# A change to a kernel

A Trainium2 kernel in raw Bass. Each change is traced through the code before it is run; then its result is given, and at the end why.

## The inputs

From the reference program:

~~~python
D_MODEL = 1024
BATCH = 1
SEQ = 256
DEPTH = 1
CTX_LEN = 256
GRID_W = 64
POOL_WINDOWS = (2, 4, 8, 16)
POOL_GROUPS = len(POOL_WINDOWS)
POOL_GROUP_DIM = 128
POOL_WIDTH = POOL_GROUPS * POOL_GROUP_DIM
GLA_HEADS = 4
GLA_DK = D_MODEL // 2
GLA_DV = D_MODEL
GLA_HK = GLA_DK // GLA_HEADS
GLA_HV = GLA_DV // GLA_HEADS
GLA_GATE_RANK = 16
GLA_GATE_NORMALIZER = 16.0
GLA_CHUNK = 64
N_BRANCHES = 2
IN_WIDTHS = (POOL_WIDTH, GLA_DK, GLA_DK, GLA_DV, GLA_DV, N_BRANCHES * D_MODEL, 2 * GLA_GATE_RANK)
IN_SPLITS = tuple(int(s) for s in np.cumsum(IN_WIDTHS)[:-1])
D_IN = int(sum(IN_WIDTHS))
N_GROUPS = 4
EXPERTS_PER_GROUP = 8
N_EXPERTS = N_GROUPS * EXPERTS_PER_GROUP
TOP_K_IN_GROUP = 2
D_EXPERT = D_MODEL // 2
MOD_CHUNKS = 6
EPS = 1e-6
DEPTH_2 = 2
CHUNK = 64
RMS_EPS = 1e-6
DN_WIDTH = D_MODEL // 2
DN_DHEAD = 128
DN_HEADS = DN_WIDTH // DN_DHEAD
DN_CONV = 4
SA_WIDTH = D_MODEL // 4
SA_DHEAD = 64
SA_HEADS = SA_WIDTH // SA_DHEAD
SA_DKV = SA_DHEAD
IDX_HEADS = 4
def setup_inputs(seed=0):
    out = dict(first_inputs(seed))
    for name, value in second_inputs(seed + 1).items():
        if name != "x":
            out[name + "_2"] = value
    return out
def setup_inputs(seed=0):
    import zlib
    import numpy as np
    out = dict(_drawn_inputs(seed))
    spreads = {}
    factors = {'router_grp_b': 8.0,
     'router_exp_b': 4.342,
     'hg_lb_2': 8.0,
     'hg_norm_2': 10.397,
     'gla_onorm_g': 2.914,
     'dn_norm_2': 5.892,
     'g_ffn_post_2': 3.044}
    for name, (base, spread) in spreads.items():
        noise = np.random.default_rng([zlib.crc32(name.encode()), seed]).standard_normal(out[name].shape)
        drawn = base * np.exp(spread * noise) if base else spread * noise
        out[name] = jnp.asarray(drawn.astype(out[name].dtype))
    for name, factor in factors.items():
        out[name] = (out[name] * factor).astype(out[name].dtype)
    return out
~~~

## The kernel

This version passes the check below. Parts that the changes do not touch are left out, as marked.

~~~python
from contextlib import ExitStack
import numpy as np
import concourse.bass as bass
from concourse import mybir
ALU = mybir.AluOpType
ACT = mybir.ActivationFunctionType
F32 = mybir.dt.float32
I32 = mybir.dt.int32
AX = mybir.AxisListType
P = 128
D = 1024
T = 256
KT = D // P
TT = T // P
# ... lines 15 to 24 left out
GH = 4
GDK = 512
# ... lines 27 to 34 left out
DNH = 4
# ... lines 36 to 38 left out
SAD = 64
TOPK = 64
HG = 256
D_FF = 2816
FFT = D_FF // P
FFN_CONV = 3
LAYERS = 2
U0, Q0, K0, V0, G0, GT0, LR0 = 0, 512, 1024, 1536, 2560, 3584, 5632
AQ0, AK0, AV0, AZ0, AB0, BQ0, BK0, BV0, BQI0, BKI0, BWI0, CQ0, CI0 = (
# ... lines 48 to 60 stand in the diff
    r, c = i[:, None], i[None, :]
    same = (r // CH) == (c // CH)
    parts = {
# ... lines 64 to 91 left out
    offs, arrs, at = {}, [], 0
# ... lines 93 to 100 left out
ROWS_B = [("g_mix_pre_2", 8), ("g_mix_post_2", 8), ("g_ffn_pre_2", 8), ("g_ffn_post_2", 8), ("dn_conv_2", 48),
          ("dn_norm_2", 1), ("hg_norm_2", 1), ("hg_lb_2", 2)]
NA = sum(n for _, n in ROWS_A)
NB = sum(n for _, n in ROWS_B)
NC3 = FFN_CONV * 2 * FFT
NC_HEAD = P - NB
LCOLS = NB + NC3
def row_at(rows, name):
    at = 0
    for n, k in rows:
        if n == name:
            return at
        at += k
    raise KeyError(name)
def build(nc, W, out):
    offs, _ = constants()
    ctx = ExitStack()
    with ctx:
# ... lines 119 to 126 left out
        def C(name):
            a, n = offs[name]
            return cst[:, a:a + n]
        ring = sb("ring", [P, 6, SLAB])
        colsA = sb("colsA", [P, NA])
        colsL = sb("colsL", [P, 2, LCOLS])
        logs = sb("logs", [P, 2, 8])
# ... lines 134 to 139 left out
        xT = sb("xT", [P, KT, T])
# ... lines 141 to 154 left out
        PS = ctx.enter_context(nc.psum_tensor("PS", [P, 8, 512], F32))
# ... lines 156 to 170 left out
        out_done = sem("out_done")
        psum_full = sem("psum_full")
        psum_free = [sem(f"psum_free{b}") for b in range(8)]
        idle = sem("idle")
        stages = [psum_full, *psum_free, idle, *ll]
        def S(name):
            if name not in sems:
                stages.append(sem(name))
            return sems[name]
        class Phase:
            def __init__(self, base=0):
                self.units, self.base, self.n, self.layer = [], base, 8 - base, 0
            def bank(self, pe, key):
                u = len(self.units)
                b = self.base + u % self.n
                self.units.append((self.layer, key))
                if u >= self.n:
                    pe.wait_ge(psum_free[b], u // self.n)
                return b
            def read(self, eng, key):
# ... lines 191 to 200 stand in the diff
            def __init__(self, eng, name):
# ... lines 202 to 210 left out
        out_T = out.rearrange("a t d -> (a t) d")
# ... lines 212 to 287 left out
        hT = A3.take(KT, T)
        cat = A3.take(KT, T)
        sc3 = A3.take(KT, T)
        cs = A3.take(12, T)
        sz = A3.take(DNH, T)
        eG = A3.take(DNH, T)
        DT = A3.take(DNH, TT, P)
# ... lines 295 to 314 left out
        cf = X3.take(2, T)
# ... lines 316 to 336 left out
        TK = Area(tok, 120)
        ab = TK.take(TT, 8)
        beta, gt, zt, Gc, eGc, eRc, bG = (TK.take(TT, 4) for _ in range(7))
# ... lines 340 to 343 left out
        gated = A3.view[:, 4096:4096 + FFT * T].rearrange("p (f t) -> p f t", f=FFT)
        gcv = A3.view[:, 10240:10240 + 2048].rearrange("p (b j t) -> p b j t", b=2, j=4)
        fT = A3.view[:, 12288:12288 + 2048].rearrange("p (k t) -> p k t", k=KT)
# ... lines 347 to 353 stand in the diff
        def ffn_tap(j, f):
            at = NB + j * 2 * FFT + f
            return colsL[:, ph3.layer, at:at + 1]
        PARAMS = []
        at = 0
# ... lines 359 to 363 left out
        for l in range(LAYERS):
            at = 0
# ... lines 366 to 421 left out
        where3 = {(n, j): i for i, (n, j, _) in enumerate(SL3)}
        loads3, total3 = [], [0, 0, 0]
        for i, (_, _, parts) in enumerate(SL3):
            total3[i % 3] += 16 * len(parts)
            loads3.append(total3[i % 3])
        last_unit3 = {}
# ... lines 428 to 432 left out
        def _(pe):
            mm = nc.tensor.matmul
            def tiles(ph, key, parts, K, start=0):
                b = ph.bank(pe, key)
                for place, lhsT, rhs in parts:
                    for k in range(K):
                        last = mm(PS[:, b, place] if not isinstance(place, tuple) else PS[place[0], b, place[1]],
                                  lhsT(k), rhs(k), start=(k == 0), stop=(k == K - 1))
                last.then_inc(psum_full, 1)
# ... lines 442 to 448 left out
            nc.tensor.transpose(PS[:, b, 0:16], rowsA[0:16, :], C("ident")[0:16, 0:16]).then_inc(psum_full, 1)
# ... lines 450 to 460 left out
            nc.tensor.transpose(PS[:, b, 0:NA], rowsA[:, :], C("ident")[0:NA, 0:NA]).then_inc(psum_full, 1)
# ... lines 462 to 474 left out
                    last = nc.tensor.transpose(PS[:, 0, f * P:(f + 1) * P], mrow[:, f * P:(f + 1) * P], C("ident"))
# ... lines 476 to 482 left out
            def when_ready(counts, view):
                seen = set()
                def rows(k):
                    if k not in seen:
                        seen.add(k)
                        for name, n in counts(k):
                            pe.wait_ge(S(name), n)
                    return view(k)
                return rows
# ... lines 492 to 506 left out
                nc.tensor.transpose(PS[:, b, l * LCOLS:l * LCOLS + P], rowsB[:, l, :], C("ident"))
# ... lines 508 to 694 left out
                    last = nc.tensor.transpose(PS[:, 4, f * P:(f + 1) * P], hidt[:, f * P:(f + 1) * P], C("ident"))
# ... lines 696 to 740 left out
            half = lambda i: slice(i * T, (i + 1) * T)
            def slab3(name, j=0, k=KT, n=512):
                i = where3[(name, j)]
                pe.wait_ge(ll[i % 3], total3[i % 3] * ph3.layer + loads3[i])
                return ring[:, i % 3, 0:k * n].rearrange("p (k n) -> p k n", k=k)
            def by_feature(w, key, c0, ntile, rhs, K=KT):
# ... lines 747 to 761 stand in the diff
                    last = nc.tensor.transpose(PS[:, b, i * P:(i + 1) * P], v, C("ident"))
                last.then_inc(psum_full, 1)
# ... lines 764 to 782 stand in the diff
                tiles(ph3, "wi", [(slice(t * 4, t * 4 + 4), *by_tok(w, BWI0 - BQI0, 4, t)) for t in range(TT)], KT)
                last_unit3[where3[("bi", 0)]] = "wi"
                for key in (("qi", 0), "ki"):
                    ph3.freed(pe, key)
                at = lambda t: slice(t * P, (t + 1) * P)
# ... lines 788 to 793 left out
                    pairs_by_rows("is", qi, kii, t)
# ... lines 795 to 801 stand in the diff
                w = slab3("cqf")
                by_feature(w, "cq", 0, 2, h)
                by_feature(w, "cf", 256, 2, h)
# ... lines 805 to 824 left out
                at = lambda t: slice(t * P, (t + 1) * P)
# ... lines 826 to 934 left out
                for g in range(2):
                    b = ph3.bank(pe, ("oa", g))
                    first = True
                    for i in range(2):
                        f = 2 * g + i
                        for t in range(TT):
                            mm(PS[:, b, i * T + t * P:i * T + (t + 1) * P], u[:, t, f, :], QK[:, f, t, :], start=first,
                               stop=False, skip_group_check=True)
                            first = False
# ... lines 944 to 971 left out
                pe.wait_ge(S("oa_ready"), due("oa_ready", 1))
                waited = []
                def mixers(k):
                    if k == 6 and not waited:
# ... lines 976 to 1014 stand in the diff
            sp.dma_start(cst[:, 0:early], W["consts"][:, 0:early]).then_inc(consts_in, 16)
            for s, name in enumerate(("ctx", "x")):
                sp.dma_start(xraw[:, s, :, :], W[name][0].rearrange("(t p) d -> p t d", p=P)).then_inc(x_in, 16)
# ... lines 1018 to 1049 left out
            first = {s: (src, k) for s, src, k in expert_weights(0)}
# ... lines 1051 to 1066 left out
            for l in range(LAYERS):
                ph3.layer = l
                for i, (name, j, parts) in enumerate(SL3):
                    if l or i >= 3:
# ... lines 1071 to 1074 left out
                        else:
                            sp.wait_ge(S("down_read"), due("down_read", SL3[before][1] + 1))
                        ph3.layer = l
                    for q, (wn, r0, r1, c0, c1, o) in enumerate(parts):
                        k, n = (r1 - r0) // P, c1 - c0
# ... lines 1080 to 1088 stand in the diff
            link = Chain(act, "act_step")
# ... lines 1090 to 1250 left out
            v2 = lambda v: v.rearrange("p (j t) -> p j t", j=2)
            link = Chain(act, "act_step")
            for l in range(LAYERS):
                ph3.layer = l
                def rs3(view, n, key, width=T):
                    b = ph3.read(act, key)
                    return rsqrt_mean(view, n, PS[:, b, 0:width], b, lambda e: ph3.freed(e, key))
                def rs3_all(view, parts):
                    for i, (n, key) in enumerate(parts):
                        b = ph3.read(act, key)
                        A(view[:, i * 512:(i + 1) * 512], PS[:, b, :], ACT.Ln, scale=1.0 / n, bias=C("eps"))\
                            .then_inc(psum_free[b], 1)
                    for n, key in parts:
                        ph3.freed(act, key)
                    return A(view, view, ACT.Exp, scale=-0.5)
# ... lines 1266 to 1281 stand in the diff
                b = ph3.read(act, "bv")
                A(vtk, PS[:, b, 0:TT * SAD].rearrange("p (t n) -> p t n", t=TT), ACT.Copy).then_inc(psum_free[b], 1)
# ... lines 1284 to 1289 left out
                for t in range(TT):
                    for par in range(2):
                        if t:
                            act.wait_ge(S("relu_used"), due("relu_used", par + 1))
# ... lines 1294 to 1317 stand in the diff
                b = ph3.read(act, "ci")
                A(cit, PS[:, b, :].rearrange("p (t n) -> p t n", t=TT), ACT.Copy).then_inc(psum_free[b], 1)
# ... lines 1320 to 1348 left out
                A(sc3[:, 0:4, :], cat[:, 0:4, :], ACT.Square).then_inc(S("oa_squares"), 1)
                rs3_all(fT[:, 0:4, :].rearrange("p k t -> p (k t)"), [(P, ("oam", g)) for g in range(2)])\
                    .then_inc(S("oam_ready"), 1)
                evac("oc", cat[:, 6:8, :])
# ... lines 1353 to 1379 stand in the diff
# ... lines 1380 to 1390 left out
            V.tensor_tensor(sqb[:, :, T:2 * T], xT[:, :, :], xT[:, :, :], ALU.mult).then_inc(S("squares"), 1)
# ... lines 1392 to 1688 left out
            v2 = lambda v: v.rearrange("p (j t) -> p j t", j=2)
# ... lines 1690 to 1709 stand in the diff
                per_head = lambda v: v.rearrange("p t h -> p h t").unsqueeze(3).broadcast_to([P, DNH, TT, P])
                V.tensor_copy(gx, per_head(gt)).then_inc(S("gx_ready"), 1)
                V.tensor_copy(bx, per_head(beta)).then_inc(S("gx_ready"), 1)
# ... lines 1713 to 1762 left out
                conv_tiles(1, "ak")
# ... lines 1764 to 1774 stand in the diff
                link(V.tensor_copy(Gc, G4[:, 0]))
                V.tensor_tensor(eRc, G4[:, 1], Gc, ALU.subtract).then_inc(psum_free[b], 1)
                ph3.freed(dve, "G")
                dve.sem_inc(S("Gc_ready"), 1)
                for g in range(2):
                    b = ph3.read(dve, ("Gb", g))
                    for i in range(2):
                        for t in range(TT):
                            o = (2 * i + t) * P
# ... lines 1784 to 1792 stand in the diff
                for g in range(2):
# ... lines 1794 to 1808 left out
                dve.sem_inc(S("MT_ready"), 1)
# ... lines 1810 to 1827 left out
                    V.tensor_tensor(kd[:, t], p3, h3(eRc[:, t]), ALU.mult).then_inc(S("kvb_ready"), 1)
                    V.tensor_tensor(kb[:, t], p3, h3(bG[:, t]), ALU.mult).then_inc(psum_free[b], 1)
                    ph3.freed(dve, ("kt", t))
                    dve.sem_inc(S("kvb_ready"), 1)
# ... lines 1832 to 1836 left out
                    dve.sem_inc(S("kvb_ready"), 1)
# ... lines 1838 to 1853 left out
                for lv in range(1, 6):
# ... lines 1855 to 1860 left out
                    for g in range(2):
                        if lv < 5:
                            ph3.freed(dve, ("XZ", lv, g))
# ... lines 1864 to 1870 stand in the diff
                link(ins)
# ... lines 1872 to 1882 left out
                V.tensor_scalar(args[:, 0:2, 0, :], args[:, 0:2, 0, :], 0.0, None, ALU.min).then_inc(S("hg_args"), 1)
# ... lines 1884 to 1939 left out
                ins.then_inc(S("Sh_ready"), 1)
                dve.wait_ge(S("oam_ready"), due("oam_ready", 1))
                link(V.scalar_tensor_tensor(cat[:, 0:4, :], cat[:, 0:4, :], cl("dn_norm_2"), fT[:, 0:4, :], ALU.mult, ALU.mult))
                V.tensor_tensor(cat[:, 0:4, :], cat[:, 0:4, :], sz, ALU.mult).then_inc(S("oa_ready"), 1)
# ... lines 1944 to 1965 stand in the diff
                        .then_inc(S("gated"), 1)
                for j in range(FFT // 2):
                    if j >= 2:
                        dve.wait_ge(S("gated"), due("gated", j - 1))
                    for v in range(2):
                        b = ph3.read(dve, ("up", j, v))
                        conv([gcv[:, j % 2, 2 * v + i, :] for i in range(2)], [PS[:, b, i * T:(i + 1) * T] for i in range(2)],
                             [[ffn_tap(q_, FFT * v + 2 * j + i) for q_ in range(FFN_CONV)] for i in range(2)])[-1]\
                            .then_inc(psum_free[b], 1)
                        ph3.freed(dve, ("up", j, v))
# ... lines 1976 to 1986 stand in the diff
# ... lines 1987 to 2026 left out
                nc.gpsimd.tensor_tensor(eR, eR, kc, ALU.mult).then_inc(S("kdec_ready"), 1)
# ... lines 2028 to 2051 left out
~~~

## The check

Each version is built for the chip and then run in the instruction-level simulator with its race detector on. The run must end, and the outputs must be finite and agree with the reference within bounds. A version can fail by a data race, a semaphore race, a deadlock, NaN or inf, wrong values, a read of memory that it has not written, or a refusal by the build. The simulator fills memory that was never written with NaN and refuses most reads of bytes that still belong to an earlier tile. The race detector takes semaphore waits and drains, with what follows from them, as order. Queue order serves between TensorE's matmuls and transposes, except in the row-tile case below; on another engine it does not order a compute instruction's write after an earlier compute instruction's read, whatever the distance. It also counts as data races, when nothing orders them, two engines on one PSUM bank and 32-partition quadrant, reads included; two matmuls from different row tiles of one tiling mode into one bank and quadrant; and two Pool instructions in which different Q7 cores both read or both write the same 16 partitions, the cores being counted from each operand's start partition. A wait on an engine's compute instruction covers its earlier compute instructions. Most reads of SBUF or PSUM bytes last written under another tensor's name are refused, padding included.

## Change 1, to the kernel above

~~~diff
--- before.py
+++ after.py
@@ -48,13 +48,16 @@
     0, 512, 1024, 1536, 2048, 2056, 2312, 2376, 2440, 2696, 2760, 2764, 3276)
 SLAB = 4096
 PER_LAYER = {
-    "AT_ready": 2, "B_ready": 12, "DT_arg": 2, "DT_exp": 1, "Gc_ready": 1, "MT_ready": 1, "Sh_ready": 1, "X0T_ready": 2,
-    "alog_exp": 1, "beta_ready": 1, "conv_ready": 2, "down_read": 5, "eGc_ready": 2, "fg_ready": 1, "g_ready": 1,
-    "gated": 11, "gelu_ready": 11, "gx_ready": 2, "h_ready3": 16, "hg_args": 1, "hg_exp": 3, "kdec_ready": 1,
-    "kvb_ready": 6, "l2_ready": 1, "lf_ready": 1, "oa_ready": 1, "oa_squares": 1, "oam_ready": 2, "oc_ready": 1,
+    "decay_exps": 4,
+    "qkv_steps": 3,
+    "dt_steps": 3,
+    "AT_ready": 2, "B_ready": 12, "DT_arg": 2, "Gc_ready": 1, "MT_ready": 1, "Sh_ready": 1, "X0T_ready": 2,
+    "conv_ready": 2, "down_read": 4, "down_first": 4, "first_copied": 4, "fg_ready": 1, "g_ready": 1,
+    "gated": 11, "gelu_ready": 11, "gx_ready": 2, "h_ready3": 32, "hg_args": 1, "hg_exp": 3, "kdec_ready": 1,
+    "kvb_ready": 6, "oa_ready": 1, "oa_squares": 1, "oam_ready": 2, "oc_ready": 1,
     "oc_squares": 1, "p_arg": 2, "p_exp": 2, "p_ready": 2, "qdec2_ready": 1, "qdec_ready": 1, "qk_levels": 2,
-    "qk_normed": 2, "qk_squares": 1, "relu_used": 4, "rs_ready": 4, "softplus": 1, "sq_f": 8, "sq_x2": 4, "v_silu": 1,
-    "x_new": 4, "zt_ready": 1,
+    "qk_normed": 2, "relu_used": 4, "rs_ready": 8, "sq_f": 12, "sq_x2": 8, "summed": 4,
+    "x_new": 8, "zt_ready": 1,
 }
 def constants():
     i = np.arange(P)
@@ -191,10 +194,14 @@
                 u = self.units.index((self.layer, key))
                 eng.wait_ge(psum_full, u + 1)
                 return self.base + u % self.n
+            def place(self, key):
+                return self.base + self.units.index((self.layer, key)) % self.n
             def freed(self, eng, key):
                 u = self.units.index((self.layer, key))
                 eng.wait_ge(psum_free[self.base + u % self.n], u // self.n + 1)
         ph1, ph2, ph3 = Phase(1), Phase(4), Phase()
+        def th(t):
+            return slice(t * P, (t + 1) * P)
         def due(name, n=1):
             return PER_LAYER[name] * ph3.layer + n
         class Chain:
@@ -347,7 +354,7 @@
         fsq = A3.view[:, 14336:14336 + 2048].rearrange("p (k t) -> p k t", k=KT)
         rs = A3.view[:, 16384:16384 + 256]
         rsb = A3.view[:, 14336:14336 + 2048]
-        outt = fT.rearrange("p k t -> p (k t)").rearrange("p (t d) -> p t d", t=TT)
+        outt = sc3.rearrange("p k t -> p (k t)").rearrange("p (t d) -> p t d", t=TT)
         def cl(name, j=0, n=1):
             a = row_at(ROWS_B, name) + j
             return colsL[:, ph3.layer, a:a + n]
@@ -747,15 +754,15 @@
                 for g in range(0, ntile, 2):
                     tiles(ph3, (key, g // 2), [(half(i), lambda k, f=g + i: w[:, k, c0 + f * P:c0 + (f + 1) * P], rhs)
                                                for i in range(2)], K)
-            def square_sums(key, src, waits):
-                b = ph3.bank(pe, key)
+            def half_sums(b, n, src, t, ready):
                 for k in range(KT):
-                    if k in waits:
-                        waits[k]()
-                    last = mm(PS[:, b, half(0)], C("ones"), src[:, k, :], start=(k == 0), stop=(k == KT - 1))
-                last.then_inc(psum_full, 1)
-            def stage(name, n=1):
-                return lambda: pe.wait_ge(S(name), due(name, n))
+                    for name, count in ready(k):
+                        pe.wait_ge(S(name), count)
+                    last = mm(PS[:, b, n * P:(n + 1) * P], C("ones"), src[:, k, th(t)], start=(k == 0), stop=(k == KT - 1))
+                last.then_inc(S("summed") if n else psum_full, 1)
+            def when_new(name, first, per=4):
+                counts = [due(name, first + k // per) for k in range(KT)]
+                return lambda k: ((name, counts[k]),) if k % per == 0 else ()
             def turn(key, parts):
                 b = ph3.bank(pe, key)
                 for i, v in enumerate(parts):
@@ -764,19 +771,57 @@
             for l in range(LAYERS):
                 ph3.layer = l
                 h = lambda k: hT[:, k, :]
-                square_sums("ms0", sc3, {0: stage("sq_x2", -1), 4: stage("sq_x2", 0)} if l else {})
+                if l == 0:
+                    b = ph3.bank(pe, "ms0")
+                    for k in range(KT):
+                        last = mm(PS[:, b, half(0)], C("ones"), sc3[:, k, :], start=(k == 0), stop=(k == KT - 1))
+                    last.then_inc(psum_full, 1)
                 w = slab3("b", n=BQI0 - AB0)
                 def by_tok(w, c0, n, t):
                     return (lambda k: hT[:, k, t * P:(t + 1) * P], lambda k: w[:, k, c0:c0 + n])
-                first = when_ready(lambda k: (("h_ready3", due("h_ready3", k + 1)),), h)
-                tiles(ph3, "ab", [(slice(t * 8, t * 8 + 8), lambda k, t=t: first(k)[:, t * P:(t + 1) * P],
-                                   lambda k: w[:, k, 0:8]) for t in range(TT)], KT)
-                by_feature(w, "bq", BQ0 - AB0, 2, h)
-                twice = lambda w, c0: [((slice(i * 64, i * 64 + 64), half(0)), lambda k: w[:, k, c0:c0 + 64], h)
-                                       for i in range(2)]
-                tiles(ph3, "bk", twice(w, BK0 - AB0), KT)
-                tiles(ph3, "bv", [(slice(t * SAD, (t + 1) * SAD), *by_tok(w, BV0 - AB0, SAD, t)) for t in range(TT)], KT)
-                last_unit3[where3[("b", 0)]] = "bv"
+                def twice(w, c0):
+                    return [((slice(i * 64, i * 64 + 64), half(0)), lambda k: w[:, k, c0:c0 + 64], h) for i in range(2)]
+                ready = [when_ready(lambda k, t=t: (("h_ready3", due("h_ready3", KT * t + k + 1)),),
+                                    lambda k, t=t: hT[:, k, th(t)]) for t in range(TT)]
+                def token_part(b, c0, n, o, t, last_part):
+                    for k in range(KT):
+                        last = mm(PS[:, b, o + t * n:o + (t + 1) * n], ready[t](k), w[:, k, c0:c0 + n], start=(k == 0),
+                                  stop=(k == KT - 1))
+                    if last_part:
+                        last.then_inc(psum_full, 1)
+                def bq_part(b, t):
+                    for i in range(2):
+                        c0 = BQ0 - AB0 + i * P
+                        for k in range(KT):
+                            last = mm(PS[:, b, i * T + t * P:i * T + (t + 1) * P], w[:, k, c0:c0 + P], ready[t](k),
+                                      start=(k == 0), stop=(k == KT - 1))
+                    if t:
+                        last.then_inc(psum_full, 1)
+                def bk_part(b, t):
+                    for i in range(2):
+                        c0 = BK0 - AB0
+                        for k in range(KT):
+                            last = mm(PS[i * 64:i * 64 + 64, b, th(t)], w[:, k, c0:c0 + 64], ready[t](k),
+                                      start=(k == 0), stop=(k == KT - 1))
+                    if t:
+                        last.then_inc(psum_full, 1)
+                b_ab = ph3.bank(pe, "ab")
+                token_part(b_ab, 0, 8, 0, 0, False)
+                if l:
+                    tail_sums[0]()
+                b_bq = ph3.bank(pe, ("bq", 0))
+                bq_part(b_bq, 0)
+                b_bv = ph3.bank(pe, "bv")
+                token_part(b_bv, BV0 - AB0, SAD, 0, 0, False)
+                if l:
+                    tail_sums[1]()
+                b_bk = ph3.bank(pe, "bk")
+                bk_part(b_bk, 0)
+                token_part(b_ab, 0, 8, 0, 1, True)
+                bq_part(b_bq, 1)
+                token_part(b_bv, BV0 - AB0, SAD, 0, 1, True)
+                bk_part(b_bk, 1)
+                last_unit3[where3[("b", 0)]] = "bk"
                 w = slab3("bi", n=CQ0 - BQI0)
                 by_feature(w, "qi", 0, 2, h)
                 tiles(ph3, "ki", twice(w, BKI0 - BQI0), KT)
@@ -795,7 +840,7 @@
                 for name in ("aq", "ak", "av"):
                     by_feature(slab3(name), name, 0, 4, h)
                     last_unit3[where3[(name, 0)]] = (name, 1)
-                pe.wait_ge(S("qk_squares"), due("qk_squares", 1))
+                pe.wait_ge(S("qkv_steps"), due("qkv_steps", 1))
                 for g in range(4):
                     tiles(ph3, ("l2", g), [(half(i), lambda k: C("ones"), lambda k, f=2 * g + i: sc3[:, f, :])
                                            for i in range(2)], 1)
@@ -976,39 +1021,102 @@
                         pe.wait_ge(S("oc_ready"), due("oc_ready", 1))
                         waited.append(k)
                     return cat[:, k, :]
+                def out_unit(t, j, between=None):
+                    w = slab3("out", j)
+                    b = ph3.bank(pe, ("out", t, j))
+                    for i in range(4):
+                        if i == 2 and between:
+                            between()
+                        for k in range(KT):
+                            last = mm(PS[:, b, th(i)], w[:, k, th(i)], mixers(k)[:, th(t)], start=(k == 0),
+                                      stop=(k == KT - 1))
+                    last.then_inc(psum_full, 1)
+                out_unit(0, 0)
+                out_unit(0, 1)
+                bs = ph3.bank(pe, ("middle_sums", 0))
+                out_unit(1, 0, lambda: half_sums(bs, 0, fsq, 0, when_new("sq_f", 1)))
+                out_unit(1, 1, lambda: half_sums(bs, 1, sc3, 0, when_new("sq_x2", 1)))
+                bs1 = ph3.bank(pe, ("middle_sums", 1))
                 for j in range(2):
-                    by_feature(slab3("out", j), ("out", j), 0, 4, mixers)
-                    last_unit3[where3[("out", j)]] = (("out", j), 1)
-                square_sums("ms1", fsq, {2 * g: stage("sq_f", g + 1) for g in range(4)})
-                square_sums("ms2", sc3, {0: stage("sq_x2"), 4: stage("sq_x2", 2)})
-                second = when_ready(lambda k: (("h_ready3", due("h_ready3", KT + k + 1)),), h)
+                    last_unit3[where3[("out", j)]] = ("out", 1, j)
+                second = [when_ready(lambda k, t=t: (("h_ready3", due("h_ready3", (2 + t) * KT + k + 1)),),
+                                     lambda k, t=t: hT[:, k, th(t)]) for t in range(TT)]
+                def up_slab(j):
+                    slab3("up", j)
+                    return ring[:, where3[("up", j)] % 3, :].rearrange("p (v k n) -> p v k n", v=2, k=KT)
+                def up_part(b, j, v, t):
+                    w2 = up_slab(j)
+                    for i in range(2):
+                        for k in range(KT):
+                            last = mm(PS[:, b, i * T + t * P:i * T + (t + 1) * P], w2[:, v, k, th(i)], second[t](k),
+                                      start=(k == 0), stop=(k == KT - 1))
+                    if t:
+                        last.then_inc(psum_full, 1)
+                early = []
+                for j in range(2):
+                    for v in range(2):
+                        early.append((ph3.bank(pe, ("up", j, v)), j, v))
+                        up_part(*early[-1], 0)
+                        if (j, v) == (0, 0):
+                            half_sums(bs1, 0, fsq, 1, when_new("sq_f", 3))
+                        elif (j, v) == (1, 0):
+                            half_sums(bs1, 1, sc3, 1, when_new("sq_x2", 3))
+                for b, j, v in early:
+                    up_part(b, j, v, 1)
+                for j in range(2, FFT // 2):
+                    w2 = up_slab(j)
+                    for v in range(2):
+                        tiles(ph3, ("up", j, v), [(half(i), lambda k, i=i: w2[:, v, k, i * P:(i + 1) * P], h)
+                                                  for i in range(2)], KT)
                 for j in range(FFT // 2):
-                    w = slab3("up", j)
-                    w2 = ring[:, where3[("up", j)] % 3, :].rearrange("p (v k n) -> p v k n", v=2, k=KT)
-                    for v in range(2):
-                        tiles(ph3, ("up", j, v), [(half(i), lambda k, i=i: w2[:, v, k, i * P:(i + 1) * P], second)
-                                                  for i in range(2)], KT)
                     last_unit3[where3[("up", j)]] = ("up", j, 1)
+                bt = ph3.bank(pe, ("end_sums", 0))
+                if l + 1 == LAYERS:
+                    b_out = [ph3.bank(pe, ("xo", 0, g)) for g in range(2)]
                 banks = [ph3.bank(pe, ("down", g)) for g in range(4)]
-                for j in range(0, FFT, 4):
-                    kk_ = min(4, FFT - j)
-                    w = slab3("down", j // 4, kk_, D)
-                    pe.wait_ge(S("gated"), due("gated", min(j + 4, FFT) // 2))
+                for j in range(0, 16, 4):
+                    w = slab3("down", j // 4, 4, D)
+                    pe.wait_ge(S("gated"), due("gated", (j + 4) // 2))
                     for f in range(KT):
-                        for k in range(kk_):
+                        for k in range(4):
                             last = mm(PS[:, banks[f // 2], half(f % 2)], w[:, k, f * P:(f + 1) * P], gated[:, j + k, :],
-                                      start=(f % 2 == 0 and j + k == 0), stop=(f % 2 == 1 and j + k == FFT - 1),
-                                      skip_group_check=True)
-                            if j + k == FFT - 1 and f % 2 == 1:
-                                last.then_inc(psum_full, 1)
-                    if j + 4 < FFT:
-                        last.then_inc(S("down_read"), 1)
-                last_unit3[where3[("down", (FFT - 1) // 4)]] = ("down", 3)
-                square_sums("ms3", fsq, {2 * g: stage("sq_f", g + 5) for g in range(4)})
-            for t in range(TT):
-                for g in range(2):
-                    pe.wait_ge(S("x_new"), due("x_new", 3 + g))
-                    turn(("xo", t, g), [xT[:, 4 * g + k, t * P:(t + 1) * P] for k in range(4)])
+                                      start=(f % 2 == 0 and j + k == 0), stop=False, skip_group_check=True)
+                    last.then_inc(S("down_read"), 1)
+                rest = [(slab3("down", k // 4, min(4, FFT - 4 * (k // 4)), D), k) for k in range(16, FFT)]
+                pe.wait_ge(S("gated"), due("gated", FFT // 2))
+                def down_part(f, t):
+                    for w, k in rest:
+                        last = mm(PS[:, banks[f // 2], (f % 2) * T + t * P:(f % 2) * T + (t + 1) * P],
+                                  w[:, k % 4, th(f)], gated[:, k, th(t)], start=False, stop=(k == FFT - 1),
+                                  skip_group_check=True)
+                    if f % 2:
+                        last.then_inc(psum_full if t else S("down_first"), 1)
+                def out_turned(t, g, b):
+                    pe.wait_ge(S("x_new"), due("x_new", 5 + 2 * t + g))
+                    for k in range(4):
+                        last = nc.tensor.transpose(PS[:, b, th(k)], xT[:, 4 * g + k, th(t)], C("ident"))
+                    last.then_inc(psum_full, 1)
+                for f in range(KT):
+                    down_part(f, 0)
+                bt1 = ph3.bank(pe, ("end_sums", 1))
+                for f in range(KT):
+                    if f % 2 == 0:
+                        pe.wait_ge(S("first_copied"), due("first_copied", f // 2 + 1))
+                    down_part(f, 1)
+                    if f == 1:
+                        half_sums(bt, 0, fsq, 0, when_new("sq_f", 5, 2))
+                    if f == 5 and l + 1 < LAYERS:
+                        half_sums(bt, 1, sc3, 0, when_new("sq_x2", 5))
+                    if f == 6 and l + 1 == LAYERS:
+                        for g in range(2):
+                            out_turned(0, g, b_out[g])
+                for j in (4, 5):
+                    last_unit3[where3[("down", j)]] = ("down", 3)
+                tail_sums = [lambda b=bt1, r=when_new("sq_f", 9, 2): half_sums(b, 0, fsq, 1, r),
+                             lambda b=bt1, r=when_new("sq_x2", 7): half_sums(b, 1, sc3, 1, r)]
+            tail_sums[0]()
+            for g in range(2):
+                out_turned(1, g, ph3.bank(pe, ("xo", 1, g)))
         @block.sync
         def _(sp):
             early = offs["one"][0] + 1
@@ -1080,9 +1188,10 @@
                         base = q * k * n if len(parts) > 1 else 0
                         sp.dma_start(ring[:, i % 3, base:base + k * n].rearrange("p (k n) -> p k n", k=k),
                                      lw(wn, l, r0, r1, c0, c1)).then_inc(ll[i % 3], 16)
-            sp.wait_ge(S("out_copied"), 4)
-            sp.dma_start(out_T.rearrange("(t p) d -> p t d", p=P), outt).then_inc(out_done, 16)
-            sp.wait_ge(out_done, 16)
+            for t in range(TT):
+                sp.wait_ge(S("out_copied"), 2 * t + 2)
+                sp.dma_start(out_T[t * P:(t + 1) * P, :], outt[:, t, :]).then_inc(out_done, 16)
+            sp.wait_ge(out_done, 32)
         @block.scalar
         def _(act):
             A = nc.scalar.activation
@@ -1266,16 +1375,20 @@
                 def evac(key, dst, fn=ACT.Copy, **kw):
                     b = ph3.read(act, key)
                     A(dst, v2(PS[:, b, :]), fn, **kw).then_inc(psum_free[b], 1)
-                rs3(rs, D, "ms0").then_inc(S("rs_ready"), 1)
+                if l == 0:
+                    b = ph3.read(act, "ms0")
+                    link(A(rs, PS[:, b, 0:T], ACT.Ln, scale=1.0 / D, bias=C("eps")))
+                    A(rs, rs, ACT.Exp, scale=-0.5).then_inc(S("rs0_ready"), 1)
+                    act.sem_inc(psum_free[b], 1)
                 b = ph3.read(act, "ab")
                 A(ab, PS[:, b, 0:16].rearrange("p (t n) -> p t n", t=TT), ACT.Copy).then_inc(psum_free[b], 1)
                 ph3.freed(act, "ab")
-                A(beta, ab[:, :, 0:4], ACT.Sigmoid).then_inc(S("beta_ready"), 1)
+                A(beta, ab[:, :, 0:4], ACT.Sigmoid).then_inc(S("dt_steps"), 1)
                 log_exp_table()
                 act.wait_ge(S("zt_ready"), due("zt_ready", 1))
-                A(logs[:, l, 0:4], logs[:, l, 0:4], ACT.Exp).then_inc(S("alog_exp"), 1)
+                A(logs[:, l, 0:4], logs[:, l, 0:4], ACT.Exp).then_inc(S("dt_steps"), 1)
                 link(A(eRc, eRc, ACT.Exp))
-                A(eRc, eRc, ACT.Ln, bias=C("one")).then_inc(S("softplus"), 1)
+                A(eRc, eRc, ACT.Ln, bias=C("one")).then_inc(S("dt_steps"), 1)
                 evac(("bq", 0), qb)
                 b = ph3.read(act, "bk")
                 A(kbb, PS[:, b, 0:T], ACT.Copy).then_inc(psum_free[b], 1)
@@ -1294,24 +1407,24 @@
                         evac(("is", t, par), relu[:, par], ACT.Relu)
                 act.wait_ge(S("conv_ready"), due("conv_ready", 1))
                 link(A(cs[:, 0:8, :], cs[:, 0:8, :], ACT.Silu))
-                A(sc3[:, :, :], cs[:, 0:8, :], ACT.Square).then_inc(S("qk_squares"), 1)
+                A(sc3[:, :, :], cs[:, 0:8, :], ACT.Square).then_inc(S("qkv_steps"), 1)
                 act.wait_ge(S("conv_ready"), due("conv_ready", 2))
-                A(cs[:, 8:12, :], cs[:, 8:12, :], ACT.Silu).then_inc(S("v_silu"), 1)
+                A(cs[:, 8:12, :], cs[:, 8:12, :], ACT.Silu).then_inc(S("qkv_steps"), 1)
                 log_exp_table()
-                rs3_all(rsb, [(1.0, ("l2", g)) for g in range(4)]).then_inc(S("l2_ready"), 1)
+                rs3_all(rsb, [(1.0, ("l2", g)) for g in range(4)]).then_inc(S("qkv_steps"), 1)
                 evac(("cq", 0), cq, ACT.Silu)
                 evac(("cf", 0), cf, ACT.Sigmoid)
                 log_exp_table()
                 act.wait_ge(S("Gc_ready"), due("Gc_ready", 1))
-                A(eGc, Gc, ACT.Exp).then_inc(S("eGc_ready"), 1)
-                A(eRc, eRc, ACT.Exp).then_inc(S("eGc_ready"), 1)
+                A(eGc, Gc, ACT.Exp).then_inc(S("decay_exps"), 1)
+                A(eRc, eRc, ACT.Exp).then_inc(S("decay_exps"), 1)
                 act.wait_ge(S("DT_arg"), due("DT_arg", 2))
-                A(DT, DT, ACT.Exp).then_inc(S("DT_exp"), 1)
+                A(DT, DT, ACT.Exp).then_inc(S("decay_exps"), 1)
                 for g in range(2):
                     b = ph3.read(act, ("Gb", g))
                     A(eG[:, 2 * g:2 * g + 2, :], v2(PS[:, b, :]), ACT.Exp).then_inc(psum_free[b], 1)
                 act.wait_ge(S("fg_ready"), due("fg_ready", 1))
-                A(cf, cf, ACT.Ln).then_inc(S("lf_ready"), 1)
+                A(cf, cf, ACT.Ln).then_inc(S("decay_exps"), 1)
                 for t in range(TT):
                     act.wait_ge(S("p_arg"), due("p_arg", t + 1))
                     A(pr[:, t], pr[:, t], ACT.Exp, scale=SAD ** -0.5).then_inc(S("p_exp"), 1)
@@ -1353,27 +1466,69 @@
                 ph3.freed(act, "oc")
                 A(sc3[:, 6:8, :], cat[:, 6:8, :], ACT.Square).then_inc(S("oc_squares"), 1)
                 rs3(fT[:, 4:6, :].rearrange("p k t -> p (k t)"), 64, "ocm", 512).then_inc(S("oam_ready"), 1)
-                def squares(key):
-                    for g in range(4):
-                        b = ph3.read(act, key(g))
-                        A(fsq[:, 2 * g:2 * g + 2, :], v2(PS[:, b, :]), ACT.Square).then_inc(S("sq_f"), 1)
-                squares(lambda g: (("out", g // 2), g % 2))
-                rs3(rs, D, "ms1").then_inc(S("rs_ready"), 1)
-                def squares_of_x(n):
+                def squares_of(key, t, parts):
+                    b = ph3.read(act, key)
+                    A(fsq[:, parts, th(t)], PS[:, b, :].rearrange("p (k c) -> p k c", c=P), ACT.Square)\
+                        .then_inc(S("sq_f"), 1)
+                def squares_of_down(g, t):
+                    if t:
+                        b = ph3.read(act, ("down", g))
+                        src = v2(PS[:, b, :])[:, :, th(t)]
+                    else:
+                        act.wait_ge(S("first_copied"), due("first_copied", g + 1))
+                        src = fT[:, 2 * g:2 * g + 2, th(0)]
+                    A(fsq[:, 2 * g:2 * g + 2, th(t)], src, ACT.Square).then_inc(S("sq_f"), 1)
+                def squares_of_x(n, t):
                     for i in range(2):
-                        act.wait_ge(S("x_new"), due("x_new", n + i + 1))
-                        A(sc3[:, 4 * i:4 * i + 4, :], xT[:, 4 * i:4 * i + 4, :], ACT.Square).then_inc(S("sq_x2"), 1)
-                squares_of_x(0)
-                rs3(rs, D, "ms2").then_inc(S("rs_ready"), 1)
+                        act.wait_ge(S("x_new"), due("x_new", n + i))
+                        A(sc3[:, 4 * i:4 * i + 4, th(t)], xT[:, 4 * i:4 * i + 4, th(t)], ACT.Square)\
+                            .then_inc(S("sq_x2"), 1)
+                def half_root(key, n, t, summed=0):
+                    if n == 0:
+                        b = ph3.read(act, (key, t))
+                    else:
+                        act.wait_ge(S("summed"), due("summed", summed))
+                        b = ph3.place((key, t))
+                    ins = A(rs[:, th(t)], PS[:, b, th(n)], ACT.Ln, scale=1.0 / D, bias=C("eps"))
+                    if n:
+                        ins.then_inc(psum_free[b], 1)
+                        ph3.freed(act, (key, t))
+                    else:
+                        link(ins)
+                    A(rs[:, th(t)], rs[:, th(t)], ACT.Exp, scale=-0.5).then_inc(S("rs_ready"), 1)
+                for j in range(2):
+                    squares_of(("out", 0, j), 0, slice(4 * j, 4 * j + 4))
+                half_root("middle_sums", 0, 0)
+                squares_of_x(1, 0)
+                squares_of(("out", 1, 0), 1, slice(0, 4))
+                half_root("middle_sums", 1, 0, 1)
+                squares_of(("out", 1, 1), 1, slice(4, 8))
+                half_root("middle_sums", 0, 1)
+                squares_of_x(3, 1)
+                half_root("middle_sums", 1, 1, 2)
                 nc.scalar.preload_act_table_set("gelu_apprx_tanh_and_others")
                 for j in range(FFT // 2):
                     ph3.freed(act, ("up", j, 0))
                     A(gcv[:, j % 2, 0:2, :], gcv[:, j % 2, 0:2, :], ACT.Gelu_apprx_tanh).then_inc(S("gelu_ready"), 1)
                 log_exp_table()
-                squares(lambda g: ("down", g))
-                rs3(rs, D, "ms3").then_inc(S("rs_ready"), 1)
+                for g in range(4):
+                    squares_of_down(g, 0)
+                half_root("end_sums", 0, 0)
                 if l + 1 < LAYERS:
-                    squares_of_x(2)
+                    squares_of_x(5, 0)
+                    half_root("end_sums", 1, 0, 3)
+                else:
+                    b = ph3.read(act, ("xo", 0, 1))
+                    A(outt[:, 0, 512:1024], PS[:, b, :], ACT.Copy).then_inc(S("out_copied"), 1)
+                for g in range(4):
+                    squares_of_down(g, 1)
+                half_root("end_sums", 0, 1)
+                if l + 1 < LAYERS:
+                    squares_of_x(7, 1)
+                    half_root("end_sums", 1, 1, 4)
+                else:
+                    b = ph3.read(act, ("xo", 1, 1))
+                    A(outt[:, 1, 512:1024], PS[:, b, :], ACT.Copy).then_inc(S("out_copied"), 1)
         @block.vector
         def _(dve):
             V = nc.vector
@@ -1690,20 +1845,23 @@
             link = Chain(dve, "vec_step")
             for l in range(LAYERS):
                 ph3.layer = l
-                def norm(n, name):
-                    dve.wait_ge(S("rs_ready"), due("rs_ready", n))
+                def norm(name, t, at):
+                    a = row_at(ROWS_B, name)
                     for k in range(KT):
-                        V.scalar_tensor_tensor(hT[:, k, :], xT[:, k, :], cl(name, k), rs, ALU.mult, ALU.mult)\
-                            .then_inc(S("h_ready3"), 1)
-                norm(1, "g_mix_pre_2")
-                dve.wait_ge(S("beta_ready"), due("beta_ready", 1))
+                        V.scalar_tensor_tensor(hT[:, k, th(t)], xT[:, k, th(t)], colsL[:, at, a + k:a + k + 1], rs[:, th(t)],
+                                               ALU.mult, ALU.mult).then_inc(S("h_ready3"), 1)
+                if l == 0:
+                    dve.wait_ge(S("rs0_ready"), 1)
+                    for t in range(TT):
+                        norm("g_mix_pre_2", t, 0)
+                dve.wait_ge(S("dt_steps"), due("dt_steps", 1))
                 bc = lambda v: v.unsqueeze(1).broadcast_to([P, TT, 4])
                 link(V.tensor_tensor(zt, ab[:, :, 4:8], bc(logs[:, l, 4:8]), ALU.add))
                 V.scalar_tensor_tensor(eRc, zt, -1.0, zt, ALU.mult, ALU.min).then_inc(S("zt_ready"), 1)
                 link(V.tensor_scalar(zt, zt, 0.0, None, ALU.max))
-                dve.wait_ge(S("softplus"), due("softplus", 1))
+                dve.wait_ge(S("dt_steps"), due("dt_steps", 3))
                 link(V.tensor_tensor(zt, zt, eRc, ALU.add))
-                dve.wait_ge(S("alog_exp"), due("alog_exp", 1))
+                dve.wait_ge(S("dt_steps"), due("dt_steps", 2))
                 link(V.tensor_tensor(zt, zt, bc(logs[:, l, 0:4]), ALU.mult))
                 V.tensor_scalar(gt, zt, -1.0, None, ALU.mult).then_inc(S("g_ready"), 1)
                 dve.wait_ge(S("g_ready"), due("g_ready", 1))
@@ -1764,11 +1922,11 @@
                 dve.sem_inc(S("conv_ready"), 1)
                 conv_tiles(2, "av")
                 dve.sem_inc(S("conv_ready"), 1)
-                dve.wait_ge(S("l2_ready"), due("l2_ready", 1))
+                dve.wait_ge(S("qkv_steps"), due("qkv_steps", 3))
                 rq = rsb.rearrange("p (h t) -> p h t", h=8)
                 V.scalar_tensor_tensor(cs[:, 0:4, :], cs[:, 0:4, :], float(P ** -0.5), rq[:, 0:4, :], ALU.mult, ALU.mult)\
                     .then_inc(S("qk_normed"), 1)
-                dve.wait_ge(S("v_silu"), due("v_silu", 1))
+                dve.wait_ge(S("qkv_steps"), due("qkv_steps", 2))
                 V.tensor_tensor(cs[:, 4:8, :], cs[:, 4:8, :], rq[:, 4:8, :], ALU.mult).then_inc(S("qk_normed"), 1)
                 b = ph3.read(dve, "G")
                 G4 = PS[:, b, 0:16].rearrange("p (i t h) -> p i t h", i=2, t=TT)
@@ -1784,9 +1942,9 @@
                             ins = V.tensor_scalar(DT[:, 2 * g + i, t, :], PS[:, b, o:o + P], Gc[:, t, 2 * g + i:2 * g + i + 1],
                                                   0.0, ALU.subtract, ALU.min)
                     ins.then_inc(S("DT_arg"), 1)
-                dve.wait_ge(S("eGc_ready"), due("eGc_ready", 2))
+                dve.wait_ge(S("decay_exps"), due("decay_exps", 2))
                 link(V.tensor_tensor(bG, beta, eGc, ALU.mult))
-                dve.wait_ge(S("DT_exp"), due("DT_exp", 1))
+                dve.wait_ge(S("decay_exps"), due("decay_exps", 3))
                 f4 = lambda v: v.rearrange("p h t c -> p (h t) c")
                 link(V.tensor_tensor(f4(DT), f4(DT), C("incl").unsqueeze(1).broadcast_to([P, 8, P]), ALU.mult))
                 z4 = lambda v, g: v[:, 2 * g:2 * g + 2].rearrange("p h t c -> p (h t c)")
@@ -1864,7 +2022,7 @@
                         ph3.freed(dve, ("ZX", lv, g))
                     if lv == 1:
                         soften(1)
-                dve.wait_ge(S("lf_ready"), due("lf_ready", 1))
+                dve.wait_ge(S("decay_exps"), due("decay_exps", 4))
                 ph3.freed(dve, "ob")
                 for i in range(2):
                     ins = V.tensor_tensor_scan(Bc[:, i, :], C("reset")[:, T:2 * T], cf[:, i, :], 0.0, ALU.mult, ALU.add)
@@ -1944,22 +2102,24 @@
                 dve.wait_ge(S("oam_ready"), due("oam_ready", 2))
                 link(V.scalar_tensor_tensor(cat[:, 6:8, :], cat[:, 6:8, :], cl("hg_norm_2"), fT[:, 4:6, :], ALU.mult, ALU.mult))
                 V.tensor_tensor(cat[:, 6:8, :], cat[:, 6:8, :], cg, ALU.mult).then_inc(S("oc_ready"), 1)
-                def add_normed(n, name, key):
+                def add_normed(n, name, t, src, frees):
                     dve.wait_ge(S("rs_ready"), due("rs_ready", n))
                     for i in range(2):
                         for k in range(4 * i, 4 * i + 4):
-                            b = ph3.read(dve, key(k // 2))
-                            ins = V.scalar_tensor_tensor(fT[:, k, :], PS[:, b, (k % 2) * T:(k % 2 + 1) * T], cl(name, k), rs,
-                                                         ALU.mult, ALU.mult)
-                            if k % 2:
-                                ins.then_inc(psum_free[b], 1)
-                        ph3.freed(dve, key(2 * i))
-                        ph3.freed(dve, key(2 * i + 1))
-                        V.tensor_tensor(xT[:, 4 * i:4 * i + 4, :], xT[:, 4 * i:4 * i + 4, :], fT[:, 4 * i:4 * i + 4, :], ALU.add)\
-                            .then_inc(S("x_new"), 1)
-                add_normed(2, "g_mix_post_2", lambda g: (("out", g // 2), g % 2))
-                dve.wait_ge(S("x_new"), due("x_new", 2))
-                norm(3, "g_ffn_pre_2")
+                            ins = V.scalar_tensor_tensor(fT[:, k, th(t)], src(k), cl(name, k), rs[:, th(t)], ALU.mult, ALU.mult)
+                            if frees(k):
+                                ins.then_inc(psum_free[ph3.place(frees(k))], 1)
+                                ph3.freed(dve, frees(k))
+                        if not frees(4 * i + 3):
+                            link(ins)
+                        V.tensor_tensor(xT[:, 4 * i:4 * i + 4, th(t)], xT[:, 4 * i:4 * i + 4, th(t)],
+                                        fT[:, 4 * i:4 * i + 4, th(t)], ALU.add).then_inc(S("x_new"), 1)
+                for t in range(TT):
+                    add_normed(2 * t + 1, "g_mix_post_2", t, lambda k: PS[:, ph3.place(("out", t, k // 4)), th(k % 4)],
+                               lambda k: ("out", t, k // 4) if k % 4 == 3 else None)
+                    dve.wait_ge(S("x_new"), due("x_new", 2 * t + 2))
+                    dve.wait_ge(S("rs_ready"), due("rs_ready", 2 * t + 2))
+                    norm("g_ffn_pre_2", t, l)
                 def gate(j):
                     dve.wait_ge(S("gelu_ready"), due("gelu_ready", j + 1))
                     V.tensor_tensor(gated[:, 2 * j:2 * j + 2, :], gcv[:, j % 2, 0:2, :], gcv[:, j % 2, 2:4, :], ALU.mult)\
@@ -1976,11 +2136,26 @@
                     if j:
                         gate(j - 1)
                 gate(FFT // 2 - 1)
-                add_normed(4, "g_ffn_post_2", lambda g: ("down", g))
-            for t in range(TT):
-                for g in range(2):
-                    b = ph3.read(dve, ("xo", t, g))
-                    V.tensor_copy(outt[:, t, g * 512:(g + 1) * 512], PS[:, b, :]).then_inc(S("out_copied"), 1)
+                per = 2 if l + 1 < LAYERS else 1
+                for g in range(4):
+                    dve.wait_ge(S("down_first"), due("down_first", g + 1))
+                    V.tensor_copy(fT[:, 2 * g:2 * g + 2, th(0)], v2(PS[:, ph3.place(("down", g)), :])[:, :, th(0)])\
+                        .then_inc(S("first_copied"), 1)
+                def down_second(k):
+                    at = (k % 2) * T + P
+                    return PS[:, ph3.place(("down", k // 2)), at:at + P]
+                for t in range(TT):
+                    if t == 0:
+                        dve.wait_ge(S("first_copied"), due("first_copied", 4))
+                    add_normed(5 + per * t, "g_ffn_post_2", t, down_second if t else lambda k: fT[:, k, th(0)],
+                               lambda k: ("down", k // 2) if t and k % 2 else None)
+                    if l + 1 < LAYERS:
+                        dve.wait_ge(S("x_new"), due("x_new", 2 * t + 6))
+                        dve.wait_ge(S("rs_ready"), due("rs_ready", 2 * t + 6))
+                        norm("g_mix_pre_2", t, l + 1)
+                    else:
+                        b = ph3.read(dve, ("xo", t, 0))
+                        V.tensor_copy(outt[:, t, 0:512], PS[:, b, :]).then_inc(S("out_copied"), 1)
         @block.gpsimd
         def _(pool):
             def reset_stages(engines):
~~~

### Trace

**Step 1. Hunks in order.**
- PER_LAYER: merged counters (decay_exps 4, qkv_steps 3, dt_steps 3), h_ready3 32, rs_ready 8, sq_f 12, sq_x2 8, x_new 8, down_read 4, new down_first 4, first_copied 4, summed 4.
- Phase gains `place`, which gives a bank without a wait; `th(t)` is added.
- `outt` moves from fT to sc3.
- PE: `half_sums`, `when_new` and `tail_sums` replace `square_sums`. ab/bq/bv/bk are split by token half.
- PE: `qk_squares` becomes `qkv_steps`.
- PE: out, middle sums, up, down, end sums and xo are re-ordered by token half.
- SP: the store becomes two DMAs.
- ACT: rs0, merged counters, `squares_of`, `squares_of_down`, `half_root`, and ACT copies of xo with g=1.
- DVE: `norm(name, t, at)`, merged waits, half-token `add_normed`, the first_copied copies, and the next layer's norm at the end of the loop.

**Step 2. Merged counters.** dt_steps is raised only by ACT: Sigmoid 1, alog Exp 2, Ln 3. DVE waits 1, 3, 2. qkv_steps is 1 for the squares, 2 for v and 3 for l2, with waits 1, 3, 2. decay_exps is 1 and 2 for eGc and eRc, 3 for DT, 4 for cf, with waits 2, 3, 4. Each has one strict-FIFO producer, so every wait names one increment. Uses of the old names in left-out lines cannot be seen.

**Step 3. h_ready3, rs_ready, sq_f, sq_x2, x_new.** Layer 0: the first norms give h_ready3 1..16, the FFN norms 17..32, the next layer's norms 33..48. PE waits `KT * t + k + 1` and `(2 + t) * KT + k + 1`, and 33 is due in layer 1. rs_ready: middle 1..4 in the order (0,0), (1,0), (0,1), (1,1); DVE waits 1, 2, 3, 4. End: 5..8 in layer 0, 5 and 6 in the last layer, where `per` is 1. sq_f is 2+2 in the middle and 4+4 at the end, 12 in all. x_new is 1..8. All counts agree.

**Step 4. Layer start.** For l=0, `link(A(rs, ... Ln` completes before Exp, and `act.sem_inc(psum_free[b], 1)` follows the linked read. In layer 1, bank ab is taken and its t=0 part runs with no increment, then `tail_sums[0]` raises psum_full for end_sums 1, the unit registered just before ab. Then ab, bq, bv and bk complete in registration order. Each split group finishes all its K steps before the next `start=True` in that bank, so the zero-region clearing that the Trainium skill's PSUM page describes destroys no open sum.

**Step 5. Middle sums.** Units are out00, out01, ms0, out10, out11, ms1, up00, up01, up10, up11. psum_full increments: out00, out01, then ms0 from `between` inside out10, then out10 and out11; ms1 after up00's uncounted t=0 part; then up00..up11. Registration and completion match. Does PE's n=1 write collide with ACT's read of the n=0 half of the same bank? PE waits sq_x2 from `squares_of_x`, issued on ACT after the linked Ln. That wait separates them.

**Step 6. rs overwritten while DVE still reads it?** `half_root(..., 1, 0)` follows `act.wait_ge(S("x_new"), due("x_new", n + i))` with i=1, which covers the eight scaled reads. The (1,1) case and the end cases have the same wait, at 4, 6 and 8.

**Step 7. Down, first half.** At j=0, f=0, k=0 `start` clears the bank's bits, and f=1 overwrites where they are clear. The k=16..21 parts accumulate with start False. `down_part(f, 0)` raises down_first, DVE copies bank g and raises first_copied, and PE waits `first_copied` g+1 before re-entering that bank. The in-place scaling of fT follows rs_ready 5, which follows ACT's squares of fT. `link(ins)` orders the add. No conflict is found here.

**Step 8. End sums: does psum_full count match registration order?** `bt = ph3.bank(pe, ("end_sums", 0))` is registered before `banks = [ph3.bank(pe, ("down", g)) for g in range(4)]`. In layer 0, let end_sums 0 be unit U; down 0..3 are U+1..U+4. All U earlier units have counted. Increments:
- `down_part(1, 1)` executes `last.then_inc(psum_full if t else ...)`: psum_full becomes U+1.
- Only then `if f == 1: half_sums(bt, 0, fsq, 0, ...)` runs: psum_full becomes U+2.

ACT's `half_root("end_sums", 0, 0)` calls `ph3.read`, which is `eng.wait_ge(psum_full, u + 1)`, here U+1. Down 0's completion meets it, not the sums'.

**Step 9. Does another wait order that read?** Before it ACT waits first_copied 1..4 and issues four squares. PE's `half_sums` waits sq_f 5..8, raised by those squares, so PE runs after ACT's squares, just when ACT may read. Nothing makes ACT wait for U+2. `A(rs[:, th(t)], PS[:, b, th(n)], ACT.Ln` reads columns 0:128 of bank U%8 while eight matmuls write them. The link comes after the read and protects nothing. This is an unordered PE write and ACT read of the same bytes and bank, in layer 0 on any schedule. Timing favours the overlap too: down 0's second half needs only first_copied 1, while the last sums need sq_f 8.

**Step 10. The last layer.** Units are e0=U, x00=U+1, x01=U+2, d0..d3=U+3..U+6, e1=U+7. ACT's read of e0 has the same early wait. `ph3.read(dve, ("xo", 0, 0))` waits only U+2, met by d0 and e0, while x00 is written after f=6. That is a second early read.

**Step 11. Final bank takes.** `ph3.bank(pe, ("xo", 1, 0))` is unit U+8, on e0's bank, and waits `psum_free[b]` at (U+8)//8, which includes e0's release. In the last layer only `half_root("end_sums", 0, ...)` runs; with n=0 it takes the `link(ins)` arm and never raises psum_free. The xo copies raise only `out_copied`. PE would therefore stop there for ever. This comes at the end of layer 1, well after step 9.

**Step 12. Remaining places.** `outt` over sc3: PE's last sc3 sums precede the up outputs and DVE's chain. SP waits 2 and 4 on `out_copied`, but DVE and ACT both raise it, so 2 should be one increment from each; ACT's second copy needs rs for t=1, which does not by itself hold DVE. This is minor next to the findings above.

**Step 13. Weighing.** Two faults stand. The psum_full mismatch at end_sums 0 is in layer 0 and present on every schedule. The missing psum_free release hangs PE at the very end of layer 1. The race should be met first: the detector is expected to report the PE write against ACT's Ln read in the end_sums bank. The hang is the alternative only if races are reported after the run ends.

Verdict before the run: it fails with a data race (chance of passing: 3 in 100).

### Result

The version failed with a data race.

~~~text
PsumBankConflict: PSUM bank conflict (core 0): Activation READ(PS) and the earlier PE WRITE(PS) both use PSUM bank 5, partitions 0-31, and nothing orders them: the earlier instruction is PE instruction #3612 and engine Activation is only synchronized with PE instructions through #3611.
Prior Instruction I-3270 :  PE Matmult wait:S[sq_f]>=5 out=[dt.float32@PS_set+2560:[[4096, 128], [1, 128]]] in=[dt.float32@arena_set+14336:[[22100, 128], [1, 128]], dt.float32@cst_set+128:[[3046, 128], [1, 128]]] start_tensor_calc=True stop_tensor_calc=False tile_size=(128, 128) tile_position=(0, 0) 
Current Instruction I-5941 : ACT Activation wait:S[psum_full]>=134 out=[dt.float32@arena_set+16384:[[22100, 128], [1, 128]]] in=[dt.float32@PS_set+2560:[[4096, 128], [1, 128]], dt.float32@cst_set+256:[[3046, 128], [1, 1]], 0.0009765625, 0] func=ActivationFunctionType.Ln  update:S[act_step]++1
~~~

## Trying a fix

Steps 8 and 9: ACT's wait psum_full>=134 makes end_sums 0 unit 133, bank 5; PE #3611 supplies 134 and the sums begin at #3612. Completions must follow registration; steps 10 and 11 need the same for xo, plus an end_sums 0 release.

~~~diff
--- before.py
+++ after.py
@@ -1072,7 +1072,8 @@
                     last_unit3[where3[("up", j)]] = ("up", j, 1)
                 bt = ph3.bank(pe, ("end_sums", 0))
+                banks = [ph3.bank(pe, ("down", g)) for g in range(3)]
                 if l + 1 == LAYERS:
                     b_out = [ph3.bank(pe, ("xo", 0, g)) for g in range(2)]
-                banks = [ph3.bank(pe, ("down", g)) for g in range(4)]
+                banks.append(ph3.bank(pe, ("down", 3)))
                 for j in range(0, 16, 4):
                     w = slab3("down", j // 4, 4, D)
@@ -1104,5 +1105,5 @@
                         pe.wait_ge(S("first_copied"), due("first_copied", f // 2 + 1))
                     down_part(f, 1)
-                    if f == 1:
+                    if f == 0:
                         half_sums(bt, 0, fsq, 0, when_new("sq_f", 5, 2))
                     if f == 5 and l + 1 < LAYERS:
@@ -1519,4 +1520,5 @@
                     half_root("end_sums", 1, 0, 3)
                 else:
+                    act.sem_inc(psum_free[ph3.place(("end_sums", 0))], 1)
                     b = ph3.read(act, ("xo", 0, 1))
                     A(outt[:, 0, 512:1024], PS[:, b, :], ACT.Copy).then_inc(S("out_copied"), 1)
~~~

Completion now follows registration: end_sums 0, down 0 to 2, both early xo units in the last layer, down 3, end_sums 1. The final xo takes reuse the banks of end_sums 0, released after its linked Ln, and down 0, released by DVE. The earlier sums wait for sq_f 8, which needs only the first-half copies, so no cycle appears. Left-out consumers of merged counters or ring slots could still hide a second fault. Chance of passing: 84 in 100.

The patched version passed the check.

The run confirms that the three hunks together pass; the patched version was not run on a chip. The patch cures the fault: each PSUM unit now completes in the order of its registration. No hunk ran alone, so the run does not show which of the last-layer hunks is needed. PE now issues `down_part(1, 1)` only after the sums have waited for ACT's squares. Registering `down` 0 before `end_sums` 0 would also match the completions and keep `if f == 1:`; that version was not run.

## Why change 1 failed

The rule is in the code: `psum_full` is one counter, and `read` waits for the unit's registration index plus one. That wait covers unit u only if the unit's own increment is among the first u + 1, which completing in registration order ensures; otherwise another wait must order the read. Before the change `square_sums` took its bank just before its matmuls and raised the counter right after them. A chip would be harmed too: the Ln could take unfinished sums, and the Trainium skill's PSUM page says a TensorE write and a ScalarE read on one bank and quadrant at once raise `PSUM_COLLISION` and return wrong data.

The trace in hindsight. The trace's verdict was right. Step 8 decided it, and step 9 showed that no other wait orders the read.

Step 12 stops short rather than being false. ACT's second copy also needs `psum_full` for `("xo", 1, 1)`, whose transposes wait `x_new` 8, and DVE raises 7 and 8 only after its t=0 copy. In the other direction, DVE's second copy needs the transposes of `("xo", 1, 0)`, which PE issues after `tail_sums[0]()` has waited `sq_f` 9 to 12, and ACT raises those only after its own t=0 copy. With units completing in registration order, the two together close the `out_copied` doubt.

Step 10's early `xo` read and step 11's hang were never run by themselves, but the code supports both. The patched version has neither: the new registration order cures the read, the added `act.sem_inc` releases `end_sums` 0, and unit U+9 now falls on the bank of `down` 0, which DVE frees, instead of a never-freed `xo` bank.

To carry over. Where one counter signals many PSUM units by registration index, list registrations and increments side by side for each layer when work is split or interleaved, the last layer's extra units included, and check that each bank's last user releases it before reuse.
